# A change to a kernel

A Trainium2 kernel in Tile. Each change is traced through the code before it is run; then its result is given, and at the end why.

## The inputs

From the reference program:

~~~python
D_MODEL = 1024
BATCH = 1
SEQ = 256
DEPTH = 2
HEAD_DIM = 64
A_Q_HEADS = 8
A_KV_HEADS = 2
WINDOW = 128
B_HEADS = 8
WIN_ROWS = 8
WIN_COLS = 16
QCOLS = 16
KCOLS = QCOLS + WIN_COLS
C_Q_HEADS = 8
C_KV_HEADS = 2
A_Q = A_Q_HEADS * HEAD_DIM
A_KV = A_KV_HEADS * HEAD_DIM
B_W = B_HEADS * HEAD_DIM
C_Q = C_Q_HEADS * HEAD_DIM
C_KV = C_KV_HEADS * HEAD_DIM
BRANCH_WIDTH = A_Q
N_BRANCH = 3
IN_SIZES = (A_Q, A_KV, A_KV, B_W, B_W, B_W, C_Q, C_KV, C_KV, N_BRANCH * D_MODEL)
N_IN = A_Q + 2 * A_KV + 3 * B_W + C_Q + 2 * C_KV + N_BRANCH * D_MODEL
D_FF = 2816
META = 16
BLOCK = 128
PAD_FRONT = BLOCK - META
GRID_W = 64
ROPE_THETA = 10000.0
EPS = 1e-6
NEG = -1e30
kernel_name = "hybrid_gated_window_neighbourhood_axial_encoder"
_drawn_inputs = setup_inputs
def setup_inputs(seed: int = 0) -> dict:
    key = jax.random.key(seed)
    ks = jax.random.split(key, 17)
    f32 = jnp.float32
    def nrm(k, shape, scale):
        return jax.random.normal(k, shape, f32) * scale
    def gain(k, shape):
        return 1.0 + 0.02 * jax.random.normal(k, shape, f32)
    return {
        "x": nrm(ks[0], (BATCH, SEQ, D_MODEL), 1.0),
        "meta_tokens": nrm(ks[1], (META, D_MODEL), 1.0),
        "ffn1_norm": gain(ks[2], (DEPTH, D_MODEL)),
        "ffn1_w_in": nrm(ks[3], (DEPTH, D_MODEL, 2 * D_FF), D_MODEL ** -0.5),
        "ffn1_w_out": nrm(ks[4], (DEPTH, D_FF, D_MODEL), D_FF ** -0.5),
        "mix_norm": gain(ks[5], (DEPTH, D_MODEL)),
        "w_in": nrm(ks[6], (DEPTH, D_MODEL, N_IN), D_MODEL ** -0.5),
        "sink_a": nrm(ks[7], (DEPTH, A_Q_HEADS), 0.5),
        "rpb_b": nrm(ks[8], (DEPTH, B_HEADS, 2 * WIN_ROWS - 1, 2 * WIN_COLS - 1), 0.1),
        "qnorm_c": gain(ks[9], (DEPTH, HEAD_DIM)),
        "knorm_c": gain(ks[10], (DEPTH, HEAD_DIM)),
        "w_branch": nrm(ks[11], (DEPTH, N_BRANCH, BRANCH_WIDTH, D_MODEL), BRANCH_WIDTH ** -0.5),
        "w_out": nrm(ks[12], (DEPTH, D_MODEL, D_MODEL), D_MODEL ** -0.5),
        "ffn2_norm": gain(ks[13], (DEPTH, D_MODEL)),
        "ffn2_w_in": nrm(ks[14], (DEPTH, D_MODEL, 2 * D_FF), D_MODEL ** -0.5),
        "ffn2_w_out": nrm(ks[15], (DEPTH, D_FF, D_MODEL), D_FF ** -0.5),
        "final_norm": gain(ks[16], (D_MODEL,)),
    }
def setup_inputs(seed=0):
    import zlib
    import numpy as np
    out = dict(_drawn_inputs(seed))
    spreads = {}
    factors = {'ffn1_norm': 4.481,
     'mix_norm': 8.0,
     'sink_a': 8.0,
     'rpb_b': 4.945,
     'qnorm_c': 8.0,
     'knorm_c': 8.0,
     'ffn2_norm': 4.929,
     'final_norm': 2.86}
    for name, (base, spread) in spreads.items():
        noise = np.random.default_rng([zlib.crc32(name.encode()), seed]).standard_normal(out[name].shape)
        drawn = base * np.exp(spread * noise) if base else spread * noise
        out[name] = __import__('jax').numpy.asarray(drawn.astype(out[name].dtype))
    for name, factor in factors.items():
        out[name] = (out[name] * factor).astype(out[name].dtype)
    return out
~~~

## The kernel

This version passes the check below. Parts that the changes do not touch are left out, as marked.

~~~python
import math
from contextlib import ExitStack
import numpy as np
import concourse.bass as bass
import concourse.tile as tile
from concourse import mybir
from concourse._compat import with_exitstack
F32 = mybir.dt.float32
F32R = mybir.dt.float32r
AF = mybir.ActivationFunctionType
ALU = mybir.AluOpType
AX = mybir.AxisListType.X
PSUM = bass.MemoryType.PSUM
D = 1024
DFF = 2816
DEPTH = 2
META = 16
GRID = 256
T = GRID + META
ROWS, COLS = 4, 64
HD = 64
EPS = 1e-6
NEG = -1e30
A_Q, A_KV = 0, 512
B_Q, B_K, B_V = 768, 1280, 1792
C_Q, C_KV = 2304, 2816
GATES = 3072
def _constants():
# ... lines 29 to 35 left out
    def angles(position, freq_index, dim):
        inv = (10000.0 ** (-(np.arange(0, dim, 2) / dim))).astype(np.float32)
        return (position[None, :].astype(np.float32) * inv[freq_index][:, None]).astype(np.float32)
# ... lines 39 to 46 left out
    def window(qpos):
        ok = (np.abs(qpos[:, None] - pos[None, :]) <= 128) | ~grid[None, :]
        return np.where(ok, 0.0, NEG)
    mask_a = [window(pos[i * 128:(i + 1) * 128]) for i in range(2)]
    mask_am = window(np.tile(pos[GRID:], 8))
    mask_b = []
    for i in range(2):
        qc = 32 * i + 31 - p // ROWS
        kc = np.tile(24 * i + np.arange(40), ROWS)
        start = np.clip(qc - 8, 0, COLS - 16)
        ok = (kc[None, :] >= start[:, None]) & (kc[None, :] < start[:, None] + 16)
        mask_b.append(np.concatenate([np.where(ok, 0.0, NEG), np.zeros((128, META))], axis=1))
# ... lines 59 to 71 left out
def encoder_kernel(ctx: ExitStack, tc: tile.TileContext, x, meta_tokens, ffn1_norm, ffn1_w_in, ffn1_w_out,
# ... lines 73 to 75 left out
    PE, ACT, DVE, POOL = nc.tensor, nc.scalar, nc.vector, nc.gpsimd
    _, where = _constants()
    NCONST = consts.shape[1]
    RAW, SPLIT, PTS = 4, 4, 4
    const = ctx.enter_context(tc.tile_pool(name="const", bufs=1))
    big = ctx.enter_context(tc.tile_pool(name="big", bufs=1))
    wts = ctx.enter_context(tc.tile_pool(name="wts", bufs=2))
    sb = ctx.enter_context(tc.tile_pool(name="sb", bufs=2))
    ps = ctx.enter_context(tc.tile_pool(name="ps", bufs=1, space=PSUM))
    counter = [0]
    def nm(s):
        counter[0] += 1
        return f"{s}{counter[0]}"
    def scr():
        return sb.tile([128, 2, T], F32, name=nm("scr"), tag="scr", bufs=5)
    def acc_tile():
        return ps.tile([128, 2, 512], F32, name=nm("acc"), tag="acc", bufs=2)
    def bank(tag, bufs=1):
        return ps.tile([128, 512], F32, name=nm(tag), tag=tag, bufs=bufs)
    def bc(ap, n):
        return ap[:, None, :].to_broadcast([ap.shape[0], n, ap.shape[1]])
    flip_copy = [0]
    def late_dma(dst, src):
        tc.keep_in_program_order(nc.sync.dma_start(dst, src))
    def evac(dst, src):
        flip_copy[0] ^= 1
        if flip_copy[0]:
            ACT.copy(dst, src)
        else:
            DVE.tensor_copy(dst, src)
    cst = const.tile([128, NCONST], F32, name="cst")
    n_id = where["ident"][1]
    ACT.dma_start(cst[:, :n_id], consts[:, :n_id])
    def C(name):
        a, b = where[name]
        return cst[:, a:b]
    ident, heads = C("ident"), C("heads")
    ones = const.tile([128, 128], F32, name="ones")
    POOL.memset(ones, 1.0)
    h = big.tile([128, 8, T], F32, name="h")
    def wide():
        return sb.tile([128, 4, T], F32, name=nm("p"), tag="p", bufs=3)
    def qk(*shape, dt=F32):
        n = math.prod(shape)
        t = sb.tile([128, 1408], dt, name=nm("qk"), tag="qk", bufs=6)[:, :n]
        names = " ".join("abcd"[:len(shape)])
        return t.rearrange(f"p ({names}) -> p {names}", **dict(zip("abcd", shape)))
    norm1 = sb.tile([128, 128], F32, name="norm1", tag="dg", bufs=2)[:16]
    ACT.dma_start(norm1, ffn1_norm.rearrange("l (k p) -> (l k) p", p=128))
    pt = bank("s", 3)
    for _ in range(10):
# ... lines 127 to 130 left out
    for half in range(2):
# ... lines 132 to 135 left out
    gcol = const.tile([128, 60], F32, name="gcol")
# ... lines 137 to 142 left out
    def load_pair(j):
        pt = bank("s", 3)
        for i in range(2):
            for k in range(2):
                c0 = (2 * j + k) * 128
                PE.transpose(pt[:, (2 * i + k) * 128:(2 * i + k + 1) * 128], x_nat[i][:, c0:c0 + 128], ident)
        hv = h[:, 2 * j:2 * j + 2, :GRID].rearrange("p k (c r) -> p k r c", r=ROWS)
        pv = pt.rearrange("p (i k r c) -> p i k r c", i=2, k=2, r=2)
        ACT.copy(hv[:, :, 0:2, :], pv[:, 0])
        DVE.tensor_copy(hv[:, :, 2:4, :], pv[:, 1])
    gshuf = const.tile([128, 4], F32, name="gshuf")
    swap16 = [(i + 16) % 32 for i in range(32)]
    sink = const.tile([128, DEPTH, 8], F32, name="sink")
    in_mixer = [False]
    unit_no = [0]
    def lo_engine():
        unit_no[0] += 1
        return POOL if in_mixer[0] and unit_no[0] % 3 == 0 else DVE
    def unit(nk, loads, pairs=False):
        n = nk * 256
        raw = wts.tile([128, 1024], F32, name=nm("raw"), tag="raw", bufs=RAW)
        hi = wts.tile([128, 1024], F32R, name=nm("hi"), tag="hi", bufs=SPLIT)
        lo = wts.tile([128, 1024], F32R, name=nm("lo"), tag="lo", bufs=SPLIT)
        for dst, src in loads:
# ... lines 167 to 178 left out
    def plain(w, r0, nk, c0):
        units = []
        while nk:
            n = min(nk, 4)
            units.append(unit(n, [(lambda t, n=n: t.rearrange("p (k c) -> p k c", k=n),
                                   w[r0:r0 + n * 128, c0:c0 + 256].rearrange("(k p) c -> p k c", p=128))]))
            r0 += n * 128
            nk -= n
        return units
    def head_pairs(w, c0, half):
        units = []
        for r0 in (0, 512):
            loads = []
            for g in range(2):
                src = w[r0:r0 + 512, c0 + g * 256 + half * 128:c0 + g * 256 + half * 128 + 128]
                loads.append((lambda t, g=g: t.rearrange("p (k g c) -> p k g c", k=4, g=2)[:, :, g, :],
                              src.rearrange("(k p) c -> p k c", p=128)))
            units.append(unit(4, loads, pairs=True))
        return units
    def branch_rows(w, c0, paired):
        if not paired:
            return plain(w, 0, 4, c0)
        src = w[:, c0:c0 + 256].rearrange("(g t p) c -> g p t c", g=2, t=4)
        return [unit(4, [(lambda t, g=g: t[g * HD:(g + 1) * HD].rearrange("p (k c) -> p k c", k=4), src[g])
                         for g in range(2)])]
    def mm(acc, units, xh, xl, xk, n):
        rows = [(hi, lo, kk) for hi, lo in units for kk in range(hi.shape[1])]
        for k, (hi, lo, kk) in enumerate(rows):
            if isinstance(xh, list):
                rh, rl = xh[k // 4][:, k % 4, :n], xl[k // 4][:, k % 4, :n]
            else:
                rh, rl = xh[:, xk + k, :n], xl[:, xk + k, :n]
            for m in range(2):
                o = acc[:, m, :n]
                a, b = hi[:, kk, m * 128:(m + 1) * 128], lo[:, kk, m * 128:(m + 1) * 128]
                PE.matmul(o, a, rh, start=k == 0, stop=False)
                PE.matmul(o, a, rl, start=False, stop=False)
                PE.matmul(o, b, rh, start=False, stop=k == len(rows) - 1)
    def residual(mp, units, xh, xl, n, nxt):
        a = acc_tile()
        mm(a, units, xh, xl, 0, n)
        hv = h[:, 2 * mp:2 * mp + 2, :n]
        DVE.scalar_tensor_tensor(hv, a[:, :, :n], 0.5, hv, op0=ALU.mult, op1=ALU.add)
        if nxt is not None:
            nxt.pair(mp, n)
    def split(hi, lo, src):
        ACT.copy(hi, src)
        DVE.tensor_tensor(lo, src, hi.bitcast(F32), op=ALU.subtract)
    def rsqrt(dst, v, tmp):
        ACT.activation(dst, v, AF.Sqrt)
        DVE.reciprocal(dst, dst)
        DVE.tensor_tensor(tmp, dst, dst, op=ALU.mult)
        DVE.tensor_tensor(tmp, tmp, v, op=ALU.mult)
        DVE.tensor_scalar(tmp, tmp, -0.5, 1.5, op0=ALU.mult, op1=ALU.add)
        DVE.tensor_tensor(dst, dst, tmp, op=ALU.mult)
    class Norm:
        def __init__(self, g0):
            self.g0 = g0
            self.xh = big.tile([128, 8, T], F32R, name=nm("xh"), tag="xh")
            self.xl = big.tile([128, 8, T], F32R, name=nm("xl"), tag="xl")
            self.ss = big.tile([128, 2, T], F32, name=nm("ss"), tag="ss")
# ... lines 240 to 253 left out
        def finish(self, n):
            pt = bank("s", 3)
            for i in range(2):
                PE.matmul(pt[:, :n], ones, self.ss[:, i, :n], start=i == 0, stop=i == 1)
            r = big.tile([128, T], F32, name=nm("rstd"), tag="rstd", bufs=1)
            t = scr()
            DVE.tensor_scalar(t[:, 0, :n], pt[:, :n], 1.0 / D, EPS, op0=ALU.mult, op1=ALU.add)
            rsqrt(r[:, :n], t[:, 0, :n], t[:, 1, :n])
            return r
    def other_gains():
        grows = sb.tile([128, 128], F32, name="grows", tag="dg", bufs=2)[:44]
        for i, g in enumerate((mix_norm, ffn2_norm)):
            late_dma(grows[16 * i:16 * i + 16], g.rearrange("l (k p) -> (l k) p", p=128))
        late_dma(grows[32:40], final_norm.rearrange("(k p) -> k p", p=128))
        for i, g in enumerate((qnorm_c, knorm_c)):
            late_dma(grows[40 + 2 * i:42 + 2 * i].rearrange("l (r d) -> l r d", r=2),
                     g[:, None, :].to_broadcast([DEPTH, 2, HD]))
        pt = bank("pv")
        PE.transpose(pt[:, :44], grows, ident[:44, :44])
        DVE.tensor_copy(gcol[:, 16:], pt[:, :44])
        DVE.stream_shuffle(gshuf, gcol[:, 56:60], swap16)
    def ffn(w1, w2, norm, nxt, n, first=None):
        r = rb = None
        for half, (k0, nk) in enumerate(((0, 12), (12, 10))):
            hh = big.tile([128, 12, T], F32R, name=nm("hh"), tag="hh")
            hl = big.tile([128, 12, T], F32R, name=nm("hl"), tag="hl")
            for j in range(nk // 2):
# ... lines 281 to 286 left out
                mm(ua, plain(w1, 0, 8, DFF + (k0 + 2 * j) * 128), norm.xh, norm.xl, 0, n)
                g = scr()[:, :, :n]
                gate, up = ga[:, :, :n], ua[:, :, :n]
                if half == 0 and j == 0:
                    u = scr()[:, :, :n]
                    ACT.copy(g, gate)
                    ACT.copy(u, up)
                    gate, up = g, u
                DVE.tensor_tensor(g, gate, rb, op=ALU.mult)
# ... lines 296 to 298 left out
                split(hh[:, 2 * j:2 * j + 2, :n], hl[:, 2 * j:2 * j + 2, :n], g)
            if first and not half:
                other_gains()
            for mp in range(4):
                residual(mp, plain(w2, k0 * 128, nk, mp * 256), hh, hl, n, nxt if half else None)
    def small(shape=(128, 8)):
        return sb.tile(list(shape), F32, name=nm("sm"), tag="sm", bufs=14)
    def scores(p, i, s, den, mx, add, start, scale):
        n = s.shape[1]
        if scale is None:
            DVE.tensor_tensor_reduce(p[:, i, :n], s, add, -0.125, start, op0=ALU.add, op1=ALU.min,
                                     accum_out=mx[:, i:i + 1])
            ACT.activation(p[:, i, :n], p[:, i, :n], AF.Exp, bias=mx[:, i:i + 1], scale=-1.0,
                           accum_out=den[:, i:i + 1])
        else:
            DVE.tensor_reduce(mx[:, i:i + 1], s, axis=AX, op=ALU.max)
            DVE.tensor_scalar(mx[:, i:i + 1], mx[:, i:i + 1], scale, -1.0, op0=ALU.mult, op1=ALU.mult)
            ACT.activation(p[:, i, :n], s, AF.Exp, bias=mx[:, i:i + 1], scale=scale, accum_out=den[:, i:i + 1])
    def add_sinks(den, mx, sinks, n):
        e = small()
        DVE.tensor_tensor(e[:, :n], sinks, mx[:, :n], op=ALU.add)
        ACT.activation(e[:, :n], e[:, :n], AF.Exp)
        DVE.tensor_tensor(den[:, :n], den[:, :n], e[:, :n], op=ALU.add)
    def normalise(p, den):
        n = p.shape[1]
        DVE.reciprocal(den[:, :n], den[:, :n])
        DVE.tensor_tensor(p, p, den[:, :n, None].to_broadcast([128, n, p.shape[2]]), op=ALU.mult)
    def backwards(ap, blocks):
        return bass.AP(tensor=ap.tensor, offset=ap.offset + 127, ap=[list(ap.ap[0]), [128, blocks], [-1, 128]])
    def weighted(pv, vm, pmt, both, of_tile):
        for t in range(4 if vm is not None else 0):
            PE.matmul(pv[:, t * 128:(t + 1) * 128], vm[:, t * 128:(t + 1) * 128], pmt, start=t == 0, stop=False)
        for t, pts in enumerate(both):
            for kt in range(2):
                for g in range(2):
                    a, b = of_tile(t, g, kt, pts)
                    PE.matmul(pv[g * HD:(g + 1) * HD, t * 128:(t + 1) * 128], a, b,
                              start=vm is None and kt == 0, stop=kt == 1 and (vm is None or t == 3))
    def spread_meta(dst, src):
        DVE.tensor_tensor(dst, src, C("head_of")[:, :, None].to_broadcast([128, 8, HD]), op=ALU.mult)
    def v_prep(vt, meta_queries):
        vrep = sb.tile([128, 8, META], F32, name=nm("vrep"), tag="vrep", bufs=1)
        DVE.tensor_copy(vrep, vt[:, None, GRID:].to_broadcast([128, 8, META]))
        pt = bank("s", 3)
        for i in range(2):
            PE.transpose(pt[:, i * 128:(i + 1) * 128], vt[:, i * 128:(i + 1) * 128], ident)
        PE.transpose(pt[:, 256:384], vrep.rearrange("p a b -> p (a b)"), ident)
        v01 = sb.tile([128, 2, 128], F32, name=nm("v01"), tag="v01", bufs=2)
        DVE.tensor_copy(v01, pt[:, :256].rearrange("p (a b) -> p a b", a=2))
        vm = sb.tile([128, 8, HD], F32, name=nm("vm"), tag="vm", bufs=2)
        vv = pt[:, 256:384].rearrange("p (g d) -> p g d", g=2)
        for t in range(4):
            DVE.tensor_tensor(vm[:, 2 * t:2 * t + 2, :], vv,
                              C("head_of")[:, 2 * t:2 * t + 2, None].to_broadcast([128, 2, HD]), op=ALU.mult)
        v16 = None
        if meta_queries:
            PE.transpose(pt[:META, 384:512], vt[:, GRID:], ident)
            v16 = sb.tile([META, 128], F32, name=nm("v16"), tag="v16", bufs=1)
            DVE.tensor_copy(v16, pt[:META, 384:512])
        return v01, vm.rearrange("p h d -> p (h d)"), v16
    def grouped(br, q, kk, vt, oh, ol, masks, mask_m, sinks, sink_m, rq, meta_queries):
        v01, vm, v16 = v_prep(vt, meta_queries)
        if rq is None:
            nsink = small()
            DVE.tensor_scalar(nsink, sinks, -1.0, None, op0=ALU.mult)
        def products(qi, half, pm):
            p, mx, den = wide(), small(), small()
            for i in range(4):
                t, g = 2 * half + i // 2, i % 2
                s = bank("s", 3)[:, :T]
                PE.matmul(s, q[g * HD:(g + 1) * HD, t, qi * 128:(qi + 1) * 128], kk[g * HD:(g + 1) * HD, :],
                          start=True, stop=True)
                if rq is None:
                    scores(p, i, s, den, mx, masks[qi], nsink[:, 4 * g + t:4 * g + t + 1], None)
                else:
                    c = qi * 8 + 2 * t + g
                    scores(p, i, s, den, mx, None, None, rq[:, c:c + 1])
            if rq is None:
                e = small()
                DVE.tensor_copy(e[:, :4].rearrange("p (t g) -> p t g", g=2),
                                sinks.rearrange("p (g t) -> p t g", g=2)[:, 2 * half:2 * half + 2, :])
                add_sinks(den, mx, e[:, :4], 4)
            normalise(p[:, :, :GRID], den)
            DVE.tensor_tensor(pm[:, 4 * half:4 * half + 4], p[:, :, GRID:],
                              den[:, :4, None].to_broadcast([128, 4, META]), op=ALU.mult)
            return p
        def turned(p):
            both = []
            for t2 in range(2):
                pt = bank("s", 3)
                for g in range(2):
                    for kt in range(2):
                        PE.transpose(pt[:, (2 * g + kt) * 128:(2 * g + kt + 1) * 128],
                                     p[:, 2 * t2 + g, kt * 128:(kt + 1) * 128], ident)
                pts = sb.tile([128, 512], F32, name=nm("pts"), tag="pts", bufs=PTS)
                ACT.copy(pts, pt)
                both.append(pts)
            return both
        def values(qi, pm, both):
            pmt = sb.tile([128, 128], F32, name=nm("pmt"), tag="pmt", bufs=2)
            pt = bank("s", 3)
            PE.transpose(pt[:, :128], pm.rearrange("p a b -> p (a b)"), ident)
            DVE.tensor_copy(pmt, pt[:, :128])
            pv = bank("pv")
            weighted(pv, vm, pmt, both, lambda t, g, kt, pts: (
                v01[:, kt, g * HD:(g + 1) * HD], pts[:, (2 * g + kt) * 128:(2 * g + kt + 1) * 128]))
            sl = (slice(None), slice(4 * br, 4 * br + 4), slice(qi * 128, (qi + 1) * 128))
            split(oh[sl], ol[sl], pv.rearrange("p (t q) -> p t q", t=4))
        def meta_products():
            qm = sb.tile([128, 4, META], F32, name=nm("qm"), tag="qm", bufs=1)
            DVE.tensor_copy(qm, q[:, :, GRID:])
            qm = qm.rearrange("p t j -> p (t j)")
            s = bank("s", 3)[:, :T]
            for g in range(2):
                PE.matmul(s[g * HD:(g + 1) * HD, :], qm[g * HD:(g + 1) * HD, :], kk[g * HD:(g + 1) * HD, :],
                          start=True, stop=True)
            p = sb.tile([128, 1, T], F32, name=nm("pq"), tag="pq", bufs=1)
            den, mx = small(), small()
            nsm = None
            if rq is None:
                nsm = small()[:, :1]
                DVE.tensor_scalar(nsm, sink_m, -1.0, None, op0=ALU.mult)
            scores(p, 0, s, den, mx, mask_m, nsm, None if rq is None else rq[:, 16:17])
            if rq is None:
                add_sinks(den, mx, sink_m, 1)
            normalise(p[:, 0:1, :], den)
            return p
        last = None
        for qi in range(2):
            pm = sb.tile([128, 8, META], F32, name=nm("pm"), tag="pm", bufs=2)
            done = []
            for half in range(2):
                p = products(qi, half, pm)
                if last is not None:
                    last()
                yield
                last = lambda p=p, qi=qi, half=half, pm=pm, done=done: (
                    done.extend(turned(p)), values(qi, pm, done) if half else None)
        if meta_queries:
            p = meta_products()
        last()
        if not meta_queries:
            return
        yield
        pt = bank("s", 3)
        for kt in range(2):
            PE.transpose(pt[:, kt * 128:(kt + 1) * 128], p[:, 0, kt * 128:(kt + 1) * 128], ident)
        PE.transpose(pt[:META, 256:384], p[:, 0, GRID:], ident)
        pts = sb.tile([128, 512], F32, name=nm("pts"), tag="pts", bufs=PTS)
        evac(pts[:, :256], pt[:, :256])
        evac(pts[:META, 256:384], pt[:META, 256:384])
        pv = bank("pv")
        for g in range(2):
            o = pv[g * HD:(g + 1) * HD, :HD]
            for kt in range(2):
                PE.matmul(o, v01[:, kt, g * HD:(g + 1) * HD], pts[:, kt * 128 + g * HD:kt * 128 + (g + 1) * HD],
                          start=kt == 0, stop=False)
            PE.matmul(o, v16[:, g * HD:(g + 1) * HD], pts[:META, 256 + g * HD:256 + (g + 1) * HD],
                      start=False, stop=True)
        sl = (slice(None), slice(4 * br, 4 * br + 4), slice(GRID, T))
        split(oh[sl], ol[sl], pv[:, :4 * META].rearrange("p (t j) -> p t j", t=4))
    KB, KH = 176, 88
    def bias_load(l, qi):
        raw = qk(8, KB)
        POOL.memset(raw[:, :, 160:], 0.0)
        for a in range(4):
            for kr in range(4):
                off = l * 8 * 465 + (kr + a + 4) * 31 - (16 if qi == 0 else 24)
                src = bass.AP(tensor=rpb_b.tensor, offset=rpb_b.offset + off, ap=[[1, 32], [465, 8], [1, 40]])
                nc.sync.dma_start(raw[a::4, :, kr * 40:(kr + 1) * 40], src)
        DVE.scalar_tensor_tensor(raw, raw, 8.0, bc(C(f"mask_b{qi}"), 8), op0=ALU.mult, op1=ALU.add)
        return raw
    def neighbourhood(biases, q, kb, vb, oh, ol, meta_queries):
        vk = []
        for qi in range(2):
            for kt in range(2):
                pt = bank("s", 3)
                for t in range(4):
                    PE.transpose(pt[:KH, t * 128:(t + 1) * 128], vb[:, t, qi, kt * KH:(kt + 1) * KH], ident)
                a = sb.tile([KH, 512], F32, name=nm("vk"), tag="vk", bufs=4)
                evac(a, pt[:KH, :])
                vk.append(a)
        if meta_queries:
            vrep = sb.tile([128, 4, 8, META], F32, name=nm("vrb"), tag="pts", bufs=PTS)
            DVE.tensor_copy(vrep, vb[:, :, 0, None, 160:].to_broadcast([128, 4, 8, META]))
            pt = bank("s", 3)
            for t in range(4):
                PE.transpose(pt[:, t * 128:(t + 1) * 128], vrep[:, t].rearrange("p a b -> p (a b)"), ident)
            vm = sb.tile([128, 8, HD], F32, name=nm("vm"), tag="vm", bufs=2)
# ... lines 488 to 490 left out
            pm = sb.tile([128, 8, META], F32, name=nm("pm"), tag="pm", bufs=2)[:META]
            for g in range(2):
                s = bank("s", 3)
                for t in range(4):
                    PE.matmul(s[:META, t * META:(t + 1) * META], q[g * HD:(g + 1) * HD, t, GRID:],
                              kb[g * HD:(g + 1) * HD, t, 0, 160:], start=True, stop=True)
                sv = s[:META, :4 * META].rearrange("p (t j) -> p t j", t=4)
                DVE.tensor_reduce(mx[:META, 4 * g:4 * g + 4], sv, axis=AX, op=ALU.max)
                DVE.tensor_tensor(pm.rearrange("p (t g) j -> p t g j", g=2)[:, :, g, :], sv,
                                  mx[:META, 4 * g:4 * g + 4, None].to_broadcast([META, 4, META]), op=ALU.subtract)
            ACT.activation(pm, pm, AF.Exp, scale=0.125)
            DVE.tensor_reduce(den[:META], pm, axis=AX, op=ALU.add)
# ... lines 503 to 506 left out
            pmt = sb.tile([128, 128], F32, name=nm("pmt"), tag="pmt", bufs=2)
            DVE.tensor_copy(pmt[:, :META], pt[:, :META])
            pv = bank("pv")
            for t in range(4):
                PE.matmul(pv[:, t * META:(t + 1) * META], vm[:, t * 128:(t + 1) * 128], pmt[:, :META],
                          start=True, stop=True)
            sl = (slice(None), slice(4, 8), slice(GRID, T))
            split(oh[sl], ol[sl], pv[:, :4 * META].rearrange("p (t j) -> p t j", t=4))
        def products(qi, half):
            p, mx, den = wide(), small(), small()
            for i in range(4):
                t, g = 2 * half + i // 2, i % 2
                s = bank("s", 3)[:, :KB]
                PE.matmul(s, q[g * HD:(g + 1) * HD, t, qi * 128:(qi + 1) * 128],
                          kb[g * HD:(g + 1) * HD, t, qi, :], start=True, stop=True)
                scores(p, i, s, den, mx, biases[qi][:, 2 * t + g, :], 3.0e38, None)
            normalise(p[:, :, :KB], den)
            return p
        def turned(p):
            both = []
            for t2 in range(2):
                pt = bank("s", 3)
                for g in range(2):
                    for kt in range(2):
                        PE.transpose(pt[:KH, (2 * g + kt) * 128:(2 * g + kt + 1) * 128],
                                     p[:, 2 * t2 + g, kt * KH:(kt + 1) * KH], ident)
                pts = sb.tile([128, 512], F32, name=nm("pts"), tag="pts", bufs=PTS)
                ACT.copy(pts[:KH].rearrange("p (b q) -> p b q", b=4), backwards(pt[:KH], 4))
                both.append(pts)
            return both
        def values(qi, both):
            pv = bank("pv")
            weighted(pv, None, None, both, lambda t, g, kt, pts: (
                vk[2 * qi + kt][:, (2 * t + g) * HD:(2 * t + g + 1) * HD],
                pts[:KH, (2 * g + kt) * 128:(2 * g + kt + 1) * 128]))
            sl = (slice(None), slice(4, 8), slice(qi * 128, (qi + 1) * 128))
            split(oh[sl], ol[sl], pv.rearrange("p (t q) -> p t q", t=4))
        last = None
        for qi in range(2):
            done = []
            for half in range(2):
                p = products(qi, half)
                if last is not None:
                    last()
                yield
                last = lambda p=p, qi=qi, half=half, done=done: (
                    done.extend(turned(p)), values(qi, done) if half else None)
        last()
    def mixer(l, norm, nxt, last):
        w = w_in[l]
        n_out = GRID if last else T
        if l == 0:
            late_dma(cst[:, n_id:], consts[:, n_id:])
            late_dma(sink, sink_a.partition_broadcast(128))
        biases = [bias_load(l, qi) for qi in range(2)]
        r = norm.finish(T)
        rb = bc(r, 2)
        xh, xl = norm.xh, norm.xl
        oh = big.tile([128, 12, T], F32R, name=nm("oh"), tag="hh")
        ol = big.tile([128, 12, T], F32R, name=nm("ol"), tag="hl")
        def proj(wt, n=T):
            a = acc_tile()
            mm(a, wt, xh, xl, 0, n)
            return a
        def q_tile():
            return qk(4, T)
        def kv_tile(tag):
            return sb.tile([128, T], F32, name=nm(tag), tag=tag, bufs=2)
        vb, kb = qk(4, 2, KB), qk(4, 2, KB)
        qb = q_tile()
        for dst, c0 in ((vb, B_V), (kb, B_K)):
            for half in range(2):
                a = proj(plain(w, 0, 8, c0 + half * 256))
                for qi in range(2):
                    t0 = qi * 96
                    for m in range(2):
                        DVE.tensor_tensor(
                            dst[:, 2 * half + m, qi, :160].rearrange("p (r c) -> p r c", r=4),
                            a[:, m, t0:t0 + 160].rearrange("p (c r) -> p r c", r=4),
                            r[:, t0:t0 + 160].rearrange("p (c r) -> p r c", r=4), op=ALU.mult)
                    DVE.tensor_tensor(dst[:, 2 * half:2 * half + 2, qi, 160:], a[:, :, GRID:T],
                                      bc(r[:, GRID:], 2), op=ALU.mult)
        for half in range(2):
            a = proj(plain(w, 0, 8, B_Q + half * 256), n_out)
            for qi in range(2):
                o = qb[:, 2 * half:2 * half + 2, qi * 128:(qi + 1) * 128]
                back = bass.AP(tensor=o.tensor, offset=o.offset + 127, ap=[list(o.ap[0]), list(o.ap[1]), [-1, 128]])
                DVE.tensor_tensor(back, a[:, :, qi * 128:(qi + 1) * 128], bc(r[:, qi * 128:(qi + 1) * 128], 2),
                                  op=ALU.mult)
            if not last:
                DVE.tensor_tensor(qb[:, 2 * half:2 * half + 2, GRID:], a[:, :, GRID:T], bc(r[:, GRID:], 2),
                                  op=ALU.mult)
        tab = None
        def rope_a(dst, src, m):
            n = src.shape[2]
            t = scr()[:, :m, :n]
            for qd in range(4):
                s0, d0 = 32 * qd, 32 * (qd ^ 1)
                DVE.tensor_tensor(t[d0:d0 + 32], src[s0:s0 + 32], bc(tab[s0:s0 + 32, 1, :n], m), op=ALU.mult)
            DVE.tensor_tensor(dst, src, bc(tab[:, 0, :n], m), op=ALU.mult)
            POOL.tensor_tensor(dst, dst, t, op=ALU.add)
        ka, va = kv_tile("k"), kv_tile("v")
        qa, qc = [None], [None]
        def a_keys():
            nonlocal tab
            tab = scr()
            DVE.tensor_tensor(tab[:, 0, :], C("cos_a"), r, op=ALU.mult)
            DVE.tensor_tensor(tab[:, 1, :], C("sin_a"), r, op=ALU.mult)
            a = proj(plain(w, 0, 8, A_KV))
            rope_a(ka[:, None, :], a[:, 0:1, :T], 1)
            DVE.tensor_tensor(va, a[:, 1, :T], r, op=ALU.mult)
        def a_queries(half):
            if not half:
                qa[0] = q_tile()
            a = proj(head_pairs(w, A_Q, half), n_out)
            rope_a(qa[0][:, 2 * half:2 * half + 2, :n_out], a[:, :, :n_out], 2)
        def mix_a():
            sink_m = None
            if not last:
                t8 = small()
                DVE.tensor_tensor(t8, sink[:, l, :], C("head_of"), op=ALU.mult)
                sink_m = sb.tile([128, 8], F32, name=nm("sinkm"), tag="sinkm", bufs=1)[:, :1]
                DVE.tensor_reduce(sink_m, t8, axis=AX, op=ALU.add)
            return grouped(0, qa[0], ka, va, oh, ol, (C("mask_a0"), C("mask_a1")), C("mask_am"), sink[:, l, :],
                           sink_m, None, not last)
        rq, rqv, t24 = (sb.tile([128, 24], F32, name=nm(x), tag=x, bufs=1) for x in ("rq", "rqv", "t24"))
        sqm = sb.tile([128, 4, META], F32, name=nm("sqm"), tag="sqm", bufs=1)
        kc, vc = kv_tile("k"), kv_tile("v")
        def rope_c(dst, u, col, m):
            n = u.shape[2]
            t = scr()[:, :m, :n]
            tb = scr()
            DVE.tensor_scalar(tb[:, 0, :], C("cos_c"), gcol[:, 56 + col:57 + col], None, op0=ALU.mult)
            DVE.tensor_scalar(tb[:, 1, :], C("sin_c"), gshuf[:, col:col + 1], None, op0=ALU.mult)
            DVE.stream_shuffle(t, u, swap16)
            POOL.tensor_tensor(dst, u, bc(tb[:, 0, :n], m), op=ALU.mult)
            DVE.tensor_tensor(t, t, bc(tb[:, 1, :n], m), op=ALU.mult)
            DVE.tensor_tensor(dst, dst, t, op=ALU.add)
        def c_keys():
            a = proj(plain(w, 0, 8, C_KV))
            u = scr()
            DVE.tensor_tensor(u[:, 0, :], a[:, 0, :T], r, op=ALU.mult)
            DVE.tensor_tensor(vc, a[:, 1, :T], r, op=ALU.mult)
            ACT.activation(u[:, 1, :], u[:, 0, :], AF.Square)
            for i in range(2):
                PE.matmul(a[:, i, T:T + 136], heads, u[:, 1, i * 136:(i + 1) * 136], start=True, stop=True)
            v2 = scr()
            rk = scr()
            DVE.tensor_scalar(v2[:, 0, :].rearrange("p (a b) -> p a b", a=2), a[:, :, T:T + 136], 1.0 / HD, EPS,
                              op0=ALU.mult, op1=ALU.add)
            rsqrt(rk[:, 0, :], v2[:, 0, :], v2[:, 1, :])
            rope_c(kc[:, None, :], u[:, 0:1, :], 2 + l, 1)
            DVE.tensor_tensor(kc, kc, rk[:, 0, :], op=ALU.mult)
        def c_queries(half):
            if not half:
                qc[0] = q_tile()
            a = proj(head_pairs(w, C_Q, half), n_out)
            u, sq = scr()[:, :, :n_out], scr()[:, :, :n_out]
            DVE.tensor_tensor(u, a[:, :, :n_out], rb[:, :, :n_out], op=ALU.mult)
            ACT.activation(sq, u, AF.Square)
            for i in range(2):
                for qi in range(2):
                    c0 = T + qi * 4 + i * 2
                    PE.matmul(a[:, 0, c0:c0 + 2], sq[:, i, qi * 128:(qi + 1) * 128], heads[:, ::HD],
                              start=True, stop=True)
            DVE.tensor_copy(rqv[:, :16].rearrange("p (q h c) -> p q h c", q=2, h=2)[:, :, half, :],
                            a[:, 0, T:T + 8].rearrange("p (q c) -> p q c", q=2))
            if not last:
                DVE.tensor_copy(sqm[:, 2 * half:2 * half + 2, :], sq[:, :, GRID:])
                if half:
                    for g in range(2):
                        rows = slice(g * HD, (g + 1) * HD)
                        PE.matmul(a[rows, 1, T:T + 1], sqm[rows].rearrange("p t j -> p (t j)"), ones[rows, :1],
                                  start=True, stop=True)
                    DVE.tensor_copy(rqv[:, 16:17], a[:, 1, T:T + 1])
            rope_c(qc[0][:, 2 * half:2 * half + 2, :n_out], u, l, 2)
            if half:
                nq = 16 if last else 17
                DVE.tensor_scalar(rqv[:, :nq], rqv[:, :nq], 1.0 / HD, EPS, op0=ALU.mult, op1=ALU.add)
                rsqrt(rq[:, :nq], rqv[:, :nq], t24[:, :nq])
                DVE.tensor_scalar(rq[:, :nq], rq[:, :nq], 0.125, None, op0=ALU.mult)
        def mix_c():
            return grouped(2, qc[0], kc, vc, oh, ol, None, None, None, None, rq, not last)
        tot, halves = [], []
        def gated(b, mp):
            if not tot:
                tot.extend(qk(4, T) for _ in range(2))
            if b == 2 and not halves:
                halves.extend([qk(4, T, dt=F32R) for _ in range(2)] for _ in range(2))
            g = sb.tile([128, 2, T], F32, name=nm("gate"), tag="gate", bufs=2)[:, :, :n_out]
            a = proj(plain(w, 0, 8, GATES + b * D + mp * 256), n_out)
            DVE.tensor_tensor(g, a[:, :, :n_out], rb[:, :, :n_out], op=ALU.mult)
            ACT.activation(g, g, AF.Tanh, scale=0.5)
            a = acc_tile()
            mm(a, branch_rows(w_branch[l, b], mp * 256, b != 1), oh, ol, 4 * b, n_out)
            i, j = divmod(2 * mp, 4)
            tt = tot[i][:, j:j + 2, :n_out]
            DVE.scalar_tensor_tensor(tt if b == 1 else g, g, 1.0, a[:, :, :n_out], op0=ALU.add, op1=ALU.mult)
            if b == 0:
                POOL.tensor_tensor(tt, tt, g, op=ALU.add)
            elif b == 2:
                DVE.tensor_tensor(tt, tt, g, op=ALU.add)
                split(halves[0][i][:, j:j + 2, :n_out], halves[1][i][:, j:j + 2, :n_out], tt)
        def weave(attention, others):
            for _ in attention:
                if others:
                    others.pop(0)()
        others = [a_keys, lambda: a_queries(0), lambda: a_queries(1), c_keys]
        weave(neighbourhood(biases, qb, kb, vb, oh, ol, not last), others)
        others += [lambda: c_queries(0), lambda: c_queries(1)]
        others += [lambda mp=mp: gated(1, mp) for mp in range(4)]
        weave(mix_a(), others)
        others += [lambda mp=mp: gated(0, mp) for mp in range(4)]
        weave(mix_c(), others)
        others += [lambda mp=mp: gated(2, mp) for mp in range(4)]
        for work in others:
            work()
        mh, ml = halves
        for mp in range(4):
            residual(mp, plain(w_out[l], 0, 8, mp * 256), mh, ml, n_out, nxt)
    class Final:
        def __init__(self):
            self.ss = big.tile([128, 2, T], F32, name=nm("ss"), tag="ss")
            self.y = [wide().rearrange("p k t -> p (k t)")[:, :D] for _ in range(2)]
        def pair(self, j, n):
            self.sq = scr() if j else self.ss
            ACT.activation(self.sq[:, :, :n], h[:, 2 * j:2 * j + 2, :n], AF.Square)
            if j in (1, 2):
                POOL.tensor_tensor(self.ss[:, :, :n], self.ss[:, :, :n], self.sq[:, :, :n], op=ALU.add)
            for k in (2 * j, 2 * j + 1):
                ACT.activation(h[:, k, :n], h[:, k, :n], AF.Copy, scale=gcol[:, 48 + k:49 + k])
            if j % 2:
                self.half(j // 2)
        def half(self, j):
            self.pt = []
            for qi in range(2):
                pt = bank("s", 3)
                for k in range(4):
                    PE.transpose(pt[:, k * 128:(k + 1) * 128], h[:, 4 * j + k, qi * 128:(qi + 1) * 128], ident)
                self.pt.append(pt)
                if j == 0:
                    evac(self.y[qi][:, :512], pt)
        def finish(self):
            dst = out[0].rearrange("(r q c) d -> q c r d", r=ROWS, q=2)
            st = bank("s", 3)
            for qi in range(2):
                for i in range(4):
                    PE.matmul(st[:, qi:qi + 1], (self.ss, self.sq)[i // 2][:, i % 2, qi * 128:(qi + 1) * 128],
                              ones[:, :1], start=i == 0, stop=i == 3)
            v, r, t = small(), small(), small()
            DVE.tensor_scalar(v[:, :2], st[:, :2], 1.0 / D, EPS, op0=ALU.mult, op1=ALU.add)
            rsqrt(r[:, :2], v[:, :2], t[:, :2])
            for qi in range(2):
                rc = r[:, qi:qi + 1]
                DVE.tensor_scalar(self.y[qi][:, :512], self.y[qi][:, :512], rc, None, op0=ALU.mult)
                ACT.activation(self.y[qi][:, 512:], self.pt[qi], AF.Copy, scale=rc)
                (nc.sync if qi == 0 else ACT).dma_start(dst[qi], self.y[qi])
    norm = Norm(0)
    load_pair(0)
# ... lines 766 to 770 left out
    for l in range(DEPTH):
        last = l == DEPTH - 1
        nxt = Norm(16 + 8 * l)
        ffn(ffn1_w_in[l], ffn1_w_out[l], norm, nxt, T, first if l == 0 else None)
        norm, nxt = nxt, Norm(32 + 8 * l)
        in_mixer[0] = True
        mixer(l, norm, nxt, last)
        in_mixer[0] = False
        norm, nxt = nxt, (Final() if last else Norm(8))
        ffn(ffn2_w_in[l], ffn2_w_out[l], norm, nxt, GRID if last else T)
        norm = nxt
    norm.finish()
_INS = ['x', 'meta_tokens', 'ffn1_norm', 'ffn1_w_in', 'ffn1_w_out', 'mix_norm', 'w_in', 'sink_a', 'rpb_b',
        'qnorm_c', 'knorm_c', 'w_branch', 'w_out', 'ffn2_norm', 'ffn2_w_in', 'ffn2_w_out', 'final_norm']
_OUTS = [((1, 256, 1024), 'float32')]
def kernel(**inputs):
# ... lines 787 to 792 left out
    for name, a in given.items():
        arrays[f"in_{name}_dram"] = a
        args.append(nc.dram_tensor(f"in_{name}_dram", a.shape, mybir.dt.from_np(a.dtype), kind="ExternalInput").ap())
    for i, (shape, dtype) in enumerate(_OUTS):
        dt = mybir.dt.from_np(np.dtype(dtype))
        args.append(nc.dram_tensor(f"out_{i}_dram", shape, dt, kind="ExternalOutput").ap())
# ... lines 799 to 804 left out
~~~

## The check

Each version is built for the chip and then run in the instruction-level simulator with its race detector on. The run must end, and the outputs must be finite and agree with the reference within bounds. A version can fail by a data race, a semaphore race, a deadlock, NaN or inf, wrong values, a read of memory that it has not written, or a refusal by the build. The simulator fills memory that was never written with NaN and refuses most reads of bytes that still belong to an earlier tile. Tile gives a tile its slot at its first write; tiles of one tag take their slots in the order in which the code first writes them, while other ready work may be reordered; a deadlock over slots is found when the kernel is built.

## Change 1, to the kernel above

~~~diff
--- before.py
+++ after.py
@@ -336,6 +336,22 @@
                               start=vm is None and kt == 0, stop=kt == 1 and (vm is None or t == 3))
     def spread_meta(dst, src):
         DVE.tensor_tensor(dst, src, C("head_of")[:, :, None].to_broadcast([128, 8, HD]), op=ALU.mult)
+    def stack_q(qs, src):
+        n = src.shape[2]
+        for g in range(2):
+            own, other = slice(g * HD, (g + 1) * HD), slice((1 - g) * HD, (2 - g) * HD)
+            dst = qs[:, g, :, :n]
+            ACT.copy(dst[own], src[own])
+            DVE.tensor_tensor(dst[other], src[own], dst[own].bitcast(F32), op=ALU.subtract)
+    def stack_k(src):
+        ks = qk(4, T, dt=F32R)
+        for g in range(2):
+            own, other = slice(g * HD, (g + 1) * HD), slice((1 - g) * HD, (2 - g) * HD)
+            for rows in (own, other):
+                ACT.copy(ks[rows, g, :], src[own])
+            for rows in (own, other):
+                DVE.tensor_tensor(ks[rows, 2 + g, :], src[own], ks[own, g, :].bitcast(F32), op=ALU.subtract)
+        return ks
     def v_prep(vt, meta_queries):
         vrep = sb.tile([128, 8, META], F32, name=nm("vrep"), tag="vrep", bufs=1)
         DVE.tensor_copy(vrep, vt[:, None, GRID:].to_broadcast([128, 8, META]))
@@ -366,8 +382,9 @@
             for i in range(4):
                 t, g = 2 * half + i // 2, i % 2
                 s = bank("s", 3)[:, :T]
-                PE.matmul(s, q[g * HD:(g + 1) * HD, t, qi * 128:(qi + 1) * 128], kk[g * HD:(g + 1) * HD, :],
-                          start=True, stop=True)
+                for part in range(2):
+                    PE.matmul(s, q[half][:, g, i // 2, qi * 128:(qi + 1) * 128], kk[:, 2 * part + g, :],
+                              start=part == 0, stop=part == 1)
                 if rq is None:
                     scores(p, i, s, den, mx, masks[qi], nsink[:, 4 * g + t:4 * g + t + 1], None)
                 else:
@@ -405,13 +422,17 @@
             sl = (slice(None), slice(4 * br, 4 * br + 4), slice(qi * 128, (qi + 1) * 128))
             split(oh[sl], ol[sl], pv.rearrange("p (t q) -> p t q", t=4))
         def meta_products():
-            qm = sb.tile([128, 4, META], F32, name=nm("qm"), tag="qm", bufs=1)
-            DVE.tensor_copy(qm, q[:, :, GRID:])
-            qm = qm.rearrange("p t j -> p (t j)")
+            qm = sb.tile([128, 2, 2, HD], F32R, name=nm("qm"), tag="qm", bufs=1)
+            POOL.memset(qm.bitcast(F32), 0.0)
+            for g in range(2):
+                for half in range(2):
+                    DVE.tensor_copy(qm[:, g, g, half * 32:half * 32 + 32].rearrange("p (t j) -> p t j", t=2),
+                                    q[half][:, g, :, GRID:])
             s = bank("s", 3)[:, :T]
             for g in range(2):
-                PE.matmul(s[g * HD:(g + 1) * HD, :], qm[g * HD:(g + 1) * HD, :], kk[g * HD:(g + 1) * HD, :],
-                          start=True, stop=True)
+                for part in range(2):
+                    PE.matmul(s, qm[:, g].rearrange("p a b -> p (a b)"), kk[:, 2 * part + g, :],
+                              start=g + part == 0, stop=g + part == 2)
             p = sb.tile([128, 1, T], F32, name=nm("pq"), tag="pq", bufs=1)
             den, mx = small(), small()
             nsm = None
@@ -475,7 +496,7 @@
                 pt = bank("s", 3)
                 for t in range(4):
                     PE.transpose(pt[:KH, t * 128:(t + 1) * 128], vb[:, t, qi, kt * KH:(kt + 1) * KH], ident)
-                a = sb.tile([KH, 512], F32, name=nm("vk"), tag="vk", bufs=4)
+                a = sb.tile([128, 2 * T], F32, name=nm("vk"), tag="vk", bufs=4)[:KH, :512]
                 evac(a, pt[:KH, :])
                 vk.append(a)
         if meta_queries:
@@ -558,6 +579,7 @@
         if l == 0:
             late_dma(cst[:, n_id:], consts[:, n_id:])
             late_dma(sink, sink_a.partition_broadcast(128))
+        vb = qk(4, 2, KB)
         biases = [bias_load(l, qi) for qi in range(2)]
         r = norm.finish(T)
         rb = bc(r, 2)
@@ -572,7 +594,7 @@
             return qk(4, T)
         def kv_tile(tag):
             return sb.tile([128, T], F32, name=nm(tag), tag=tag, bufs=2)
-        vb, kb = qk(4, 2, KB), qk(4, 2, KB)
+        kb = qk(4, 2, KB)
         qb = q_tile()
         for dst, c0 in ((vb, B_V), (kb, B_K)):
             for half in range(2):
@@ -605,21 +627,24 @@
                 DVE.tensor_tensor(t[d0:d0 + 32], src[s0:s0 + 32], bc(tab[s0:s0 + 32, 1, :n], m), op=ALU.mult)
             DVE.tensor_tensor(dst, src, bc(tab[:, 0, :n], m), op=ALU.mult)
             POOL.tensor_tensor(dst, dst, t, op=ALU.add)
-        ka, va = kv_tile("k"), kv_tile("v")
-        qa, qc = [None], [None]
+        va = kv_tile("v")
+        ka, kc, qa, qc = [], [], [], []
         def a_keys():
             nonlocal tab
             tab = scr()
             DVE.tensor_tensor(tab[:, 0, :], C("cos_a"), r, op=ALU.mult)
             DVE.tensor_tensor(tab[:, 1, :], C("sin_a"), r, op=ALU.mult)
             a = proj(plain(w, 0, 8, A_KV))
-            rope_a(ka[:, None, :], a[:, 0:1, :T], 1)
+            kf = scr()
+            rope_a(kf[:, 0:1, :], a[:, 0:1, :T], 1)
             DVE.tensor_tensor(va, a[:, 1, :T], r, op=ALU.mult)
+            ka.append(stack_k(kf[:, 0, :]))
         def a_queries(half):
-            if not half:
-                qa[0] = q_tile()
             a = proj(head_pairs(w, A_Q, half), n_out)
-            rope_a(qa[0][:, 2 * half:2 * half + 2, :n_out], a[:, :, :n_out], 2)
+            qf = scr()[:, :, :n_out]
+            rope_a(qf, a[:, :, :n_out], 2)
+            qa.append(qk(2, 2, T, dt=F32R))
+            stack_q(qa[half], qf)
         def mix_a():
             sink_m = None
             if not last:
@@ -627,11 +652,11 @@
                 DVE.tensor_tensor(t8, sink[:, l, :], C("head_of"), op=ALU.mult)
                 sink_m = sb.tile([128, 8], F32, name=nm("sinkm"), tag="sinkm", bufs=1)[:, :1]
                 DVE.tensor_reduce(sink_m, t8, axis=AX, op=ALU.add)
-            return grouped(0, qa[0], ka, va, oh, ol, (C("mask_a0"), C("mask_a1")), C("mask_am"), sink[:, l, :],
+            return grouped(0, qa, ka[0], va, oh, ol, (C("mask_a0"), C("mask_a1")), C("mask_am"), sink[:, l, :],
                            sink_m, None, not last)
         rq, rqv, t24 = (sb.tile([128, 24], F32, name=nm(x), tag=x, bufs=1) for x in ("rq", "rqv", "t24"))
         sqm = sb.tile([128, 4, META], F32, name=nm("sqm"), tag="sqm", bufs=1)
-        kc, vc = kv_tile("k"), kv_tile("v")
+        vc = kv_tile("v")
         def rope_c(dst, u, col, m):
             n = u.shape[2]
             t = scr()[:, :m, :n]
@@ -655,11 +680,11 @@
             DVE.tensor_scalar(v2[:, 0, :].rearrange("p (a b) -> p a b", a=2), a[:, :, T:T + 136], 1.0 / HD, EPS,
                               op0=ALU.mult, op1=ALU.add)
             rsqrt(rk[:, 0, :], v2[:, 0, :], v2[:, 1, :])
-            rope_c(kc[:, None, :], u[:, 0:1, :], 2 + l, 1)
-            DVE.tensor_tensor(kc, kc, rk[:, 0, :], op=ALU.mult)
+            kf = scr()
+            rope_c(kf[:, 0:1, :], u[:, 0:1, :], 2 + l, 1)
+            DVE.tensor_tensor(kf[:, 0, :], kf[:, 0, :], rk[:, 0, :], op=ALU.mult)
+            kc.append(stack_k(kf[:, 0, :]))
         def c_queries(half):
-            if not half:
-                qc[0] = q_tile()
             a = proj(head_pairs(w, C_Q, half), n_out)
             u, sq = scr()[:, :, :n_out], scr()[:, :, :n_out]
             DVE.tensor_tensor(u, a[:, :, :n_out], rb[:, :, :n_out], op=ALU.mult)
@@ -679,18 +704,22 @@
                         PE.matmul(a[rows, 1, T:T + 1], sqm[rows].rearrange("p t j -> p (t j)"), ones[rows, :1],
                                   start=True, stop=True)
                     DVE.tensor_copy(rqv[:, 16:17], a[:, 1, T:T + 1])
-            rope_c(qc[0][:, 2 * half:2 * half + 2, :n_out], u, l, 2)
+            qf = scr()[:, :, :n_out]
+            rope_c(qf, u, l, 2)
+            qc.append(qk(2, 2, T, dt=F32R))
+            stack_q(qc[half], qf)
             if half:
                 nq = 16 if last else 17
                 DVE.tensor_scalar(rqv[:, :nq], rqv[:, :nq], 1.0 / HD, EPS, op0=ALU.mult, op1=ALU.add)
                 rsqrt(rq[:, :nq], rqv[:, :nq], t24[:, :nq])
                 DVE.tensor_scalar(rq[:, :nq], rq[:, :nq], 0.125, None, op0=ALU.mult)
         def mix_c():
-            return grouped(2, qc[0], kc, vc, oh, ol, None, None, None, None, rq, not last)
+            return grouped(2, qc, kc[0], vc, oh, ol, None, None, None, None, rq, not last)
         tot, halves = [], []
         def gated(b, mp):
-            if not tot:
-                tot.extend(qk(4, T) for _ in range(2))
+            if b == 1:
+                tot.append(sb.tile([128, 2 * T], F32, name=nm("tot"), tag="vk", bufs=4).rearrange(
+                    "p (m t) -> p m t", m=2))
             if b == 2 and not halves:
                 halves.extend([qk(4, T, dt=F32R) for _ in range(2)] for _ in range(2))
             g = sb.tile([128, 2, T], F32, name=nm("gate"), tag="gate", bufs=2)[:, :, :n_out]
@@ -700,7 +729,7 @@
             a = acc_tile()
             mm(a, branch_rows(w_branch[l, b], mp * 256, b != 1), oh, ol, 4 * b, n_out)
             i, j = divmod(2 * mp, 4)
-            tt = tot[i][:, j:j + 2, :n_out]
+            tt = tot[mp][:, :, :n_out]
             DVE.scalar_tensor_tensor(tt if b == 1 else g, g, 1.0, a[:, :, :n_out], op0=ALU.add, op1=ALU.mult)
             if b == 0:
                 POOL.tensor_tensor(tt, tt, g, op=ALU.add)
@@ -711,7 +740,7 @@
             for _ in attention:
                 if others:
                     others.pop(0)()
-        others = [a_keys, lambda: a_queries(0), lambda: a_queries(1), c_keys]
+        others = [a_keys, c_keys, lambda: a_queries(0), lambda: a_queries(1)]
         weave(neighbourhood(biases, qb, kb, vb, oh, ol, not last), others)
         others += [lambda: c_queries(0), lambda: c_queries(1)]
         others += [lambda mp=mp: gated(1, mp) for mp in range(4)]
~~~

### Trace

1. Hunks in order.
 - `stack_q`, `stack_k` are new. They fill F32R tiles; `stack_k` takes a `qk`-tag tile [128,4,T].
 - `products` in `grouped`: one 64-row fp32 matmul becomes two 128-row F32R matmuls into an `s` bank.
 - `meta_products`: `qm` becomes [128,2,2,64] F32R, zeroed by POOL; four matmuls accumulate in one `s` bank.
 - `vk` tiles grow to [128,544], viewed `[:KH, :512]`.
 - `vb = qk(...)` moves above the biases.
 - `ka`, `kc`, `qa`, `qc` become lists; `kv_tile("k")` goes. `a_keys` and `a_queries` gain scr tiles `kf`, `qf`.
 - `c_keys` gains `kf = scr()`; `c_queries` gains `qf = scr()`.
 - `tot` becomes four `vk`-tag tiles, one per mp.
 - `others` becomes `[a_keys, c_keys, a_queries(0), a_queries(1)]`.

2. Stacking algebra. For g=0, rows 0-63 get `ACT.copy(dst[own], src[own])`, which is q_hi, and rows 64-127 get `src[own] - dst[own]`, which is q_lo. `stack_k` puts k_hi of head g on both row halves of index g, and k_lo on both halves of index 2+g. Does `kk[:, 2 * part + g, :]` pick the right index? Part 0 gives (q_hi+q_lo)·k_hi and part 1 gives (q_hi+q_lo)·k_lo, so the sum is the full product. The two SBUF inputs of each DVE subtract start on the same partition (0 or 64), so the Trainium skill's VectorE hang condition, two SBUF inputs in different quadrants, is not met.

3. Query index. For half=1, i=3: t=3, g=1, and the operand is `q[1][:, 1, 1, ...]`. `head_pairs` half 1 holds t = 2, 3, so index 1 is t=3. It agrees with the old `q[..., t, ...]`. The output is 128 x 272 fp32, within one bank.

4. `meta_products`. For g=1, half=1, t2=1, j=15 the column in `qm[:, 1]` is 64 + 32 + 16 + 15 = 127. The old partition was g*64 + t*16 + j = 64 + 48 + 15 = 127. The other 64 columns are zero from the memset, so every matmul may cover all 128 output partitions. `start=g+part==0` holds only for (0,0) and `stop` only for (1,1), so there is one clearing matmul and three that add. Whether the builder objects to `memset(qm.bitcast(F32))` feeding an F32R matmul is not shown; no verdict is rested on it.

5. Names before reads. `neighbourhood` yields four times, so `a_keys`, `c_keys`, `a_queries(0)` and `a_queries(1)` all run before `mix_a()` evaluates `ka[0]`. In layer 0 `mix_a` yields five times, and its first two pops are `c_queries(0)` and `c_queries(1)`, so `qc` has two entries and `kc[0]` exists at `mix_c()`. The lists are filled in time.

6. Tag `qk`, 6 slots. First writes: bias0, bias1, vb, kb, qb, ka. Can kc, the seventh, find a slot at the second yield? `vb` is read only by the transposes and the meta part ahead of the products, and bias0 ends with products(0,1), which precedes that yield. After kc: bias1, kb, qb, ka, kc. qa0 makes six. After products(1,1) bias1, kb and qb end; ka, kc, qa0, qa1, qc0, qc1 make six. The four `halves` are written after `mix_c` is exhausted. The moved `vb` only changes the call order; six slots carry it.

7. Tag `vk`, 4 slots. Four tiles in `neighbourhood`, last read by its closing `last()`. Then gated(1,0..3) append `tot[0..3]` in order, and `tot[mp]` is indexed only after its append. Gated(0) and gated(2) come later in the list. Each `tt` is first written with b=1 by the `scalar_tensor_tensor`. Nothing is read early.

8. Tag `scr`, `bufs=5`, with the new work order. `a_keys` writes `tab = scr()`, then its rope scratch `t` and `kf`. `tab` is read again in `rope_a` by `bc(tab[s0:s0 + 32, 1, :n], m)` and `bc(tab[:, 0, :n], m)`, called from `a_queries(0)` and `a_queries(1)`. Previously `c_keys` came after both; now it sits between, so `tab` stays live throughout it.

9. `c_keys` by hand, in order of first writes, after `a_keys`' own `t` and `kf` have ended:
 - start: {tab} = 1.
 - `u[:, 0, :]`: {tab, u} = 2.
 - `v2`: 3. `rsqrt(rk[:, 0, :], v2[:, 0, :], v2[:, 1, :])` first writes rk: 4. After it v2 is finished: {tab, u, rk} = 3.
 - `rope_c(kf[:, 0:1, :], u[:, 0:1, :], 2 + l, 1)`: `DVE.tensor_scalar(tb[:, 0, :], ...)`: {tab, u, rk, tb} = 4.
 - `DVE.stream_shuffle(t, u, swap16)`: {tab, u, rk, tb, t} = 5.
 - `POOL.tensor_tensor(dst, u, bc(tb[:, 0, :n], m), op=ALU.mult)`: first write of `kf`, a sixth slot.

10. Can any of the five be freed before that write?
 - `u` and `tb` are inputs of the very instruction.
 - `t` is read by `DVE.tensor_tensor(dst, dst, t, op=ALU.add)`, which needs `dst`, that is `kf`.
 - `rk` is read by `DVE.tensor_tensor(kf[:, 0, :], kf[:, 0, :], rk[:, 0, :], ...)`, again after `kf`.
 - `tab` ends only with `a_queries(1)`. Could the scheduler pull the queries forward? Their `rope_a` writes scr tiles `t` and `qf`, which come later in the code than `kf`; one tag's first writes keep code order, so they queue behind `kf`.
 None can be freed, so the write of `kf` waits on releases that wait on it. Taking slots at the `scr()` call instead would not help: kf, t and tb join tab, u and rk either way.

11. Does the old code confirm five slots as enough? There `kc` was a `kv_tile`, so rope_c had {u, rk, tb, t} = 4 in scr, and `tab` had ended. The change adds two live tiles, tab and kf, with `def scr` untouched. The count goes from 4 to 6.

12. Remaining places. `c_queries`: u, sq, tb, t, qf is at most 5, and `tab` is finished by then. `a_queries`: tab, t, qf is 3. SBUF per partition: the `k` tag drops 2 x 1088 bytes, `vk` gains 4 x 128, `qm` gains 768; the net is smaller.

13. Weighing. The arithmetic, indexing and the `qk` and `vk` slot flows close. The scr shortage in `c_keys` occurs in layer 0 on every schedule, six live tiles against five slots, and a slot deadlock is found at build time. The only other open point is the bitcast memset, which the printed lines do not settle. The forecast is a deadlock over the `scr` slots at the first write of `kf` in `c_keys`.

Verdict before the run: it deadlocks (chance of passing: 4 in 100).

### Result

The version deadlocked.

~~~text
DeadlockException: Deadlock detected!
Tile qm690_4764 (needed by I-4765, InstMemset from kernel.py::426) is waiting for a slot of tag 'qm' of pool 'sb' (bufs=1); all of that tag's slots are held by qm561_3988.
Tile scr396_3079 (needed by I-3085, InstTensorTensor from kernel.py::667) is waiting for a slot of tag 'scr' of pool 'sb' (bufs=5); all of that tag's slots are held by scr364_2886, scr393_3064, scr395_3071, scr397_3080, scr398_3081.
Tile hi525_3751 (needed by I-3754, InstTensorCopy from kernel.py::176) is waiting for a slot of tag 'hi' of pool 'wts' (bufs=4); all of that tag's slots are held by hi467_3436, hi470_3445, hi493_3573, hi496_3582.
Tile acc472_3453 (needed by I-3454, InstMatmult from kernel.py::214) is waiting for a slot of tag 'acc' of pool 'ps' (bufs=2); all of that tag's slots are held by acc418_3170, acc439_3285.
Tile raw553_3899 (needed by I-3902, InstDMACopy from kernel.py::167) is waiting for a slot of tag 'raw' of pool 'wts' (bufs=4); all of that tag's slots are held by raw524_3750, raw527_3756, raw532_3814, raw550_3893.
If the tiles on a line above must be live at the same time, raise bufs= for their tag or give some of them another tag.
  line 828, in kernel: with tile.TileContext(nc) as tc:
~~~

## Trying a fix

Steps 8 to 10 found it. On the scr line, scr396 is kf, and scr364, scr393, scr395, scr397 and scr398 are tab, u, rk, t and tb. The unused plane rk[:, 1, :] can hold kf without a sixth slot or more memory.

~~~diff
--- before.py
+++ after.py
@@ -681,8 +681,7 @@
                               op0=ALU.mult, op1=ALU.add)
             rsqrt(rk[:, 0, :], v2[:, 0, :], v2[:, 1, :])
-            kf = scr()
-            rope_c(kf[:, 0:1, :], u[:, 0:1, :], 2 + l, 1)
-            DVE.tensor_tensor(kf[:, 0, :], kf[:, 0, :], rk[:, 0, :], op=ALU.mult)
-            kc.append(stack_k(kf[:, 0, :]))
+            rope_c(rk[:, 1:2, :], u[:, 0:1, :], 2 + l, 1)
+            DVE.tensor_tensor(rk[:, 1, :], rk[:, 1, :], rk[:, 0, :], op=ALU.mult)
+            kc.append(stack_k(rk[:, 1, :]))
         def c_queries(half):
             a = proj(head_pairs(w, C_Q, half), n_out)
~~~

The peak in c_keys becomes tab, u, rk, tb and t, five tiles in five slots; v2 ends with rsqrt before t needs its slot. The planes of rk do not overlap, and no space is added. The six qk slots and four vk slots still close on a recount. The POOL.memset through a bitcast into qm, and any fault hidden behind the deadlock, remain the risk. Chance of passing: 80 in 100.

The patched version passed the check.

The run confirms that five `scr` tiles are enough for `c_keys` and that the deadlock hid no second fault that the check finds; the patched version was not run on a chip. The patch cures the fault for the check and keeps the whole change. It gives up only an early release of `rk`, whose slot is now held until `stack_k` has read it. Raising `bufs=5` in `def scr` to 6 is another place, untried, at 2176 bytes more per partition.

## Why change 1 failed

The deciding rule, a slot given at first write and first writes of one tag in code order, is the check's stated rule; the message gives the count.

In the kernel before the change, `kc` was a `kv_tile` and `c_keys` followed both `a_queries`, so the peak there was four. The other waits reported (`qm`, `hi`, `acc`, `raw`) were downstream: they went with the same patch.

On a chip. The build stops while the instructions are being ordered, so no program exists and nothing reaches a chip.

The trace in hindsight. Steps 8 to 10 decided it: the order of first writes in `c_keys`, and the test that none of the five tiles can be freed before `kf`.

Step 1 is false in "`ka`, `kc`, `qa`, `qc` become lists": `qa, qc = [None], [None]` were already lists; only `ka` and `kc` changed from tiles.

The recounts of `scr` (four before, six after) and of bytes (2176 saved against 512 and 768 added) hold.

The doubt in step 4 about `POOL.memset(qm.bitcast(F32), 0.0)` is settled for build and simulator: the patched version keeps that line and passes. The trace named no second fault, and the run showed none.

To carry over. When a change moves a piece of work ahead of the last reader of a scratch tile, or moves a result into that scratch tag, list the tag's live tiles at each first write, including tiles held across the moved piece, and compare the peak with `bufs`.
